# A change to a kernel

A Trainium2 kernel in Tile. Each change is traced through the code before it is run; then its result is given, and at the end why.

## The inputs

From the reference program:

~~~python
D_MODEL = 1024
BATCH = 1
SEQ = 2048
DEPTH = 1
DEC_BATCH = 1
DEC_SEQ = 64
PAST_LEN = 512
CHUNK = 64
D_A = D_MODEL
D_B = D_MODEL
D_MIX = D_A + D_B
CONV_A_W = 3
CONV_B_W = 4
SSM_HEADDIM = 64
SSM_HEADS = D_B // SSM_HEADDIM
SSM_GROUPS = 4
D_STATE = 128
D_XBC = D_B + 2 * SSM_GROUPS * D_STATE
SPLITS = [D_A, D_A, D_A, D_A, D_B, D_XBC, SSM_HEADS]
D_IN_PROJ = sum(SPLITS)
EPS = 1e-5
kernel_name = "hybrid_shortconv_ssd_stream_step"
_first_inputs = setup_inputs
_narrow_inputs = setup_inputs
~~~

The reference program's inputs, by name, type and shape:

~~~text
x_prompt: float32 [1, 2048, 1024]
x_sample: float32 [1, 64, 1024]
state_conv_a: float32 [1, 1, 2, 1024]
state_conv_b: float32 [1, 1, 3, 2048]
state_ssm: float32 [1, 1, 16, 64, 128]
c_prompt: float32 [1, 1024]
c_sample: float32 [1, 1024]
w_mod: float32 [1, 1024, 3072]
b_mod: float32 [1, 3072]
norm_in_w: float32 [1, 1024]
w_in: float32 [1, 1024, 7184]
conv_a_w: float32 [1, 3, 1024]
norm_a_w: float32 [1, 1024]
conv_b_w: float32 [1, 4, 2048]
conv_b_b: float32 [1, 2048]
dt_bias: float32 [1, 16]
a_log: float32 [1, 16]
d_skip: float32 [1, 16]
norm_b_w: float32 [1, 1024]
w_out: float32 [1, 2048, 1024]
norm_f_w: float32 [1024]
~~~

## The kernel

This version passes the check below. Parts that the changes do not touch are left out, as marked.

~~~python
from collections import deque
from contextlib import ExitStack
import concourse.bass as bass
import concourse.tile as tile
from concourse import mybir
from concourse._compat import with_exitstack
F32 = mybir.dt.float32
F32R = mybir.dt.float32r
AF = mybir.ActivationFunctionType
ALU = mybir.AluOpType
D = 1024
NP_TOK = 2048
NS_TOK = 64
NTOK = NP_TOK + NS_TOK
KT = D // 128
NCH = 17
NH = 16
EPS = 1e-5
PASS = ((0, 512, ((0, 512),)), (1024, 544, ((0, 272), (272, 272))))
PRODS = ("A11", "S1", "S2", "S4", "S3", "A12", "A22")
COL_B, COL_C, COL_H, COL_G, COL_Z, COL_X, COL_DT = 0, 1024, 2048, 3072, 4096, 5120, 7168
@with_exitstack
def kernel_body(
    ctx: ExitStack,
# ... lines 25 to 29 left out
):
    nc = tc.nc
    PE, ACT, DVE, POOL, SP = nc.tensor, nc.scalar, nc.vector, nc.gpsimd, nc.sync
# ... lines 33 to 37 left out
    def pool(stack, name, bufs=1, **kw):
        return stack.enter_context(tc.tile_pool(name=name, bufs=bufs, **kw))
# ... lines 40 to 55 left out
    scol = const.tile([128, KT, 2], F32, tag="scol", name="scol")
    bcol = const.tile([128, KT, 2], F32, tag="bcol", name="bcol")
# ... lines 58 to 65 left out
    stats = pool(ctx, "stats", bufs=4)
# ... lines 67 to 76 left out
    def rsqrt_mean(ss, n, out):
        ms = stats.tile([128, 1], F32, tag="ms", name="ms")
        DVE.tensor_scalar(out=ms[:n], in0=ss, scalar1=1.0 / D, scalar2=EPS, op0=ALU.mult, op1=ALU.add)
        POOL.tensor_tensor(out=out, in0=ms[:n], in1=mhalf[:n], op=ALU.pow)
    wo = {}
    def phase_project():
        stack = ExitStack()
        psum = pool(stack, "ps1", bufs=1, space=bass.MemoryType.PSUM, reuse_waits="tile")
        hstack = ExitStack()
        ring = [4, 5, 6, 7]
        def bank(no=None):
            if no is None:
                no = ring.pop(0)
                ring.append(no)
            return psum.tile([128, 512], F32, tag=f"bank{no}", name=f"bank{no}")
        for no in range(8):
            bank(no)
        lp = pool(stack, "lp", bufs=1, reuse_waits="tile")
        hs1 = pool(hstack, "hs1", bufs=1, side="right", reuse_waits="tile")
        carry_b = lp.tile([128, 16, 3], F32, tag="carry_b", name="carry_b")
        carry_a = lp.tile([128, 8, 2], F32, tag="carry_a", name="carry_a")
        wdt = lp.tile([128, 12, 48], F32R, tag="wdt", name="wdt")
        bg, later, now = deque(), deque(), [0]
        def push(cost, fn, tags=(), ready=0):
            bg.append((ready, cost, frozenset(tags), fn))
        def after(fn, tags=(), wait=1):
            later.append((now[0] + wait, frozenset(tags), fn))
        def run_later():
            for _ in range(len(later)):
                item = later.popleft()
                if item[0] <= now[0]:
                    item[2]()
                else:
                    later.append(item)
        def run_bg(credit):
            while bg and credit > 0 and bg[0][0] <= now[0]:
                item = bg.popleft()
                item[3]()
                credit -= item[1]
            return credit
        def flush(tag=None):
            def mine(tags):
                return tag is None or tag in tags
            while True:
                hit = [x for x in later if mine(x[1])]
                if hit:
                    later.remove(hit[0])
                    hit[0][2]()
                elif any(mine(x[2]) for x in bg):
# ... lines 126 to 144 stand in the diff
        raws = [hs1.tile([128, KT, 256], F32, tag=f"raw{i}", name=f"raw{i}") for i in range(2)]
        def load_rows(chunks, rows):
            out = []
            for i, (c, r) in enumerate(zip(chunks, rows)):
                t = row(r, [128, D], "xt")
                n = 128 if c < 16 else 64
                SP.dma_start(out=t[:n], in_=x_prompt[c * 128:c * 128 + 128, :] if c < 16 else x_sample)
                out.append((i * 128, n, t))
            return out
        def x_sums(xs, ss, i0=0, i1=4):
            for i, (off, n, t) in list(enumerate(xs))[i0:i1]:
                for h in range(2):
                    junk = lp.tile([128, 544], F32, tag="junk", name="junk")
                    ACT.activation(out=junk[:n, 0:512], in_=t[:n, h * 512:(h + 1) * 512], func=AF.Square,
                                   accum_out=ss[:n, i, h:h + 1])
        def x_ss():
            return stats.tile([128, 4, 2], F32, tag="ss", name="ss", bufs=2)
        def x_scale(xs, ss):
            w, n = len(xs), xs[0][1]
            ms = stats.tile([128, 4], F32, tag="ms4", name="ms4", bufs=2)
            DVE.tensor_tensor(out=ms[:n, 0:w], in0=ss[:n, 0:w, 0], in1=ss[:n, 0:w, 1], op=ALU.add)
            DVE.tensor_scalar(out=ms[:n, 0:w], in0=ms[:n, 0:w], scalar1=1.0 / D, scalar2=EPS, op0=ALU.mult, op1=ALU.add)
            POOL.tensor_tensor(out=ms[:n, 0:w], in0=ms[:n, 0:w], in1=mhalf[:n].to_broadcast([n, w]), op=ALU.pow)
            for i, (off, m, t) in enumerate(xs):
                DVE.tensor_scalar(out=t[:m], in0=t[:m], scalar1=ms[:m, i:i + 1], scalar2=None, op0=ALU.mult)
        def turn_x(xs, k):
            pt = bank()
            for off, n, t in xs:
                PE.transpose(pt[:, off:off + n], t[:n, k * 128:(k + 1) * 128], ident[:n, :n])
            return pt
        SRC = ((0, 0), (0, 1), (0, 0), (1, 1), None, (1, 0), (1, 0))
        wstate = {}
        def w_load(g):
            if g >= len(work):
                return
            raw = raws[g % 2] = hs1.tile([128, KT, 256], F32, tag=f"raw{g % 2}", name="raw")
            col = work[g][0]
            SP.dma_start(out=raw, in_=w_in[:, col:col + 256].rearrange("(k p) f -> p k f", p=128))
            wstate[g] = {"raw": raw, "w": {}}
        def quarter(raw, i, j):
            return raw[:, 4 * i:4 * i + 4, 128 * j:128 * j + 128]
        def sub(out, a, b):
            DVE.tensor_tensor(out=out, in0=a, in1=b, op=ALU.subtract)
        def w_src(g, j):
            st = wstate[g]
            return st["t3"] if SRC[j] is None else quarter(st["raw"], *SRC[j])
        def w_hi(g, j):
            w = lp.tile([128, 2, 4, 128], F32R, tag=f"w{j}", name=f"w{j}")
            wstate[g]["w"][j] = w
            ACT.copy(out=w[:, 0], in_=w_src(g, j))
        def w_lo(g, j):
            w = wstate[g]["w"][j]
            sub(w[:, 1], w_src(g, j), w[:, 0].bitcast(F32))
            st = wstate[g]
            raw = st["raw"]
            b11, b12, b21, b22 = (quarter(raw, *ij) for ij in ((0, 0), (0, 1), (1, 0), (1, 1)))
            if j == 0:
                st["t3"] = lp.tile([128, 4, 128], F32, tag="t3", name="t3")
                sub(st["t3"], b22, b12)
                sub(b12, b12, b11)
            elif j == 1:
                sub(b11, b22, b12)
            elif j == 5:
                sub(b21, b21, b11)
# ... lines 209 to 214 left out
        def product(p, g, s):
            q = PRODS[s]
            w = wstate[g]["w"][s]
            hi, lo = hq[q]
            for u, (o, n) in enumerate(PASS[p][2]):
                ps = banks[u][{0: "x", 1: "y", 2: "x", 3: "y", 4: "x", 5: "z", 6: "x"}[s]]
                for k in range(4):
                    for i, (a, h) in enumerate(((0, hi), (0, lo), (1, hi))):
                        PE.matmul(ps[:, 0:n], w[:, a, k, :], h[:, k, o:o + n],
                                  start=(s in (0, 1, 5) and k == 0 and i == 0), stop=(k == 3 and i == 2), skip_group_check=True)
        banks = {}
        def open_banks(p, g, s):
            for u in range(len(PASS[p][2])):
                b = banks.setdefault(u, {})
                if s == 0:
                    b["x"] = bank(g % 2 if p == 0 else u)
                elif s == 1:
                    b["y"] = bank(2 if p == 0 else 2 + u)
                elif s == 5:
                    b["z"] = bank(3 if p == 0 else 2 + u)
        keep = {}
        def evac(p, g, s):
            half = PASS[p][1]
            kind = work[g][1]
            if s < 3:
                keep[s] = lp.tile([128, 544], F32, tag=f"keep{s}", name=f"keep{s}")
            for u, (o, n) in enumerate(PASS[p][2]):
                b = banks[u]
                if s < 3:
                    ACT.copy(out=keep[s][:, o:o + n], in_=b["y" if s == 1 else "x"][:, 0:n])
                    continue
                f, ps, other, o2 = {3: (1, "y", 2, o), 4: (1, "x", 1, half + o), 5: (0, "z", 0, o), 6: (0, "x", None, half + o)}[s]
                r = kind["rows"][f]
                for col, m0, m in segs(o2, n, kind["base"], kind["gap"]):
                    if other is None:
                        ACT.copy(out=r[:, col:col + m], in_=b[ps][:, m0:m0 + m])
                    else:
                        DVE.tensor_tensor(out=r[:, col:col + m], in0=b[ps][:, m0:m0 + m],
                                          in1=keep[other][:, o + m0:o + m0 + m], op=ALU.add)
        def spill(dst, t, p, gap):
            c0 = 8 * p
            SP.dma_start(out=dst(c0, c0 + 8, 128), in_=t[:, 0:1024].rearrange("p (c t) -> p c t", t=128))
            if p:
                SP.dma_start(out=dst(16, 17, 64), in_=t[:, 1024 + gap:1088 + gap].rearrange("p (c t) -> p c t", t=64))
        def z_pair(t0):
            kind = {"base": 0, "gap": 0}
            def begin(p):
                kind["rows"] = [row(f, [128, 1088], "z_row") for f in range(2)]
            def done(p, f):
                t, n, r = t0 + f, 2 * PASS[p][1], kind["rows"][f]
                def dst(c0, c1, m):
# ... lines 266 to 272 left out
        def x_pair(t0):
            kind = {"base": 3, "gap": 3}
            def begin(p):
# ... lines 276 to 284 left out
            def done(p, f):
                t, r = t0 + f, kind["rows"][f]
                n = 1091 if p else 1024
                if t < 8:
                    half, slot = t // 4, t % 4
                else:
                    g = (t - 8) % 4
                    half, slot = g // 2, (4 if t < 12 else 6) + g % 2
                def dst(c0, c1, m):
# ... lines 294 to 296 left out
                def first():
# ... lines 298 to 301 left out
                    else:
                        st = stash[:, 0:96].rearrange("p (q s t) -> p q s t", q=2, s=3)
# ... lines 304 to 320 left out
        def a_pairs(t0):
# ... lines 322 to 334 left out
            def h_done(p, f):
# ... lines 336 to 341 left out
                def tap(k):
                    if k == 0:
# ... lines 344 to 346 left out
                        else:
                            st = stash[:, 96:128].rearrange("p (q s t) -> p q s t", q=2, s=2)
# ... lines 349 to 356 left out
            def gb_begin(kind, name):
                def begin(p):
# ... lines 359 to 372 left out
            def dst(f):
# ... lines 374 to 401 left out
        def dt_parts():
# ... lines 403 to 406 left out
            def load():
                held["raw"] = raw = lp.tile([128, 12, NH], F32, tag="dt_raw", name="dt_raw")
                SP.dma_start(out=raw[:, 0:8, :], in_=w_in[:, COL_DT:COL_DT + NH].rearrange("(k p) f -> p k f", p=128))
                POOL.memset(wdt[:, :, 32:48].bitcast(F32), 0.0)
                held["bias"] = stats.tile([128, NH], F32, tag="dtb", name="dtb", bufs=1)
# ... lines 412 to 414 left out
            def split_dt():
                raw = held["raw"]
# ... lines 417 to 419 left out
            def project_dt(p, r):
                half = PASS[p][1]
                dtT = held["dtT"] = row(r, [32, 1088], "dtT")
                for h2, (qa, qb, kb0) in enumerate((("A11", "A12", 4), ("S1", "A22", 8))):
                    for o, n in PASS[p][2]:
                        ps = bank()
                        for i, (q, k0) in enumerate(((qa, 0), (qb, kb0))):
                            hi, lo = hq[q]
# ... lines 428 to 431 left out
            def gather(p):
                dtT, bias = held["dtT"], held["bias"]
# ... lines 434 to 496 left out
        def gate_load(k, r):
            raw = row(r, [128, D], "raw_gate")
            SP.dma_start(out=raw, in_=w_mod.rearrange("(p k) n -> p k n", k=KT)[:, k, 2 * D:3 * D])
            gate_held[k] = raw
        def gate_part(k):
            raw = gate_held.pop(k)
            if k == 0:
                gate_held["no"] = ring.pop(0)
                gate_held["ps"] = bank(gate_held["no"])
            ps = gate_held["ps"]
            for j in range(4):
                PE.matmul(ps[32 * j:32 * j + 2, 0:256], cvec[:, :, k], raw[:, j * 256:(j + 1) * 256],
                          start=(k == 0), stop=(k == KT - 1))
            if k == KT - 1:
                gb = row(4, [128, 256], "gb")
                for j in range(4):
                    q, col = slice(32 * j, 32 * j + 2), slice(j * 256, (j + 1) * 256)
                    SP.dma_start(out=gb[q, 0:256], in_=b_mod[:, 2 * D + j * 256:2 * D + (j + 1) * 256]
                                 .partition_broadcast(2).rearrange("p o n -> p (o n)"))
                    DVE.tensor_tensor(out=gb[q, 0:256], in0=ps[q, 0:256], in1=gb[q, 0:256], op=ALU.add)
                    SP.dma_start(out=g_d[:, col], in_=gb[q, 0:256])
                ring.append(gate_held["no"])
        def load_state():
            it = gate_held["state"] = row(4, [128, 8, 128], "ssm_in")
            SP.dma_start(out=it, in_=state_ssm[0, 0].rearrange("(t e) q n -> (e q) t n", e=2))
        def turn_state():
            it = gate_held["state"]
            ot = row(5, [128, 8, 128], "ssm_t")
            for hf in range(2):
                pt = bank()
                for j in range(4):
                    PE.transpose(pt[:, j * 128:(j + 1) * 128], it[:, 4 * hf + j, :], ident)
                DVE.tensor_copy(out=ot[:, 4 * hf:4 * hf + 4, :], in_=pt.rearrange("p (j t) -> p j t", t=128))
            SP.dma_start(out=s0_d, in_=ot.rearrange("p j t -> p (j t)"))
        def sample_parts():
            c, n, held = 16, NS_TOK, {}
            sq = stats.tile([128, 2, NS_TOK], F32, tag="sqs", name="sqs", bufs=1)
            def load(hf):
                v = [row(2 + i, [128, 1024], f"smp{i}") for i in range(4)]
                xb = held["xb"] = v[0][:, 0:512].rearrange("p (s t) -> p s t", t=n)
                rb = held["rb"] = v[0][:, 512:1024].rearrange("p (h t) -> p h t", t=n)
                st = held["st"] = v[1][:, 0:512]
# ... lines 539 to 546 left out
                SP.dma_start(out=st, in_=s0_d[:, hf * 512:(hf + 1) * 512])
# ... lines 548 to 552 left out
            def decay(hf):
# ... lines 554 to 558 left out
                for h in range(8):
                    ACT.activation(out=rb[:n, h, :], in_=rb[:n, h, :], func=AF.Relu, scale=-1.0,
                                   bias=acum[:n, c, 8 * hf + h:8 * hf + h + 1])
                ACT.activation(out=rb[:n], in_=rb[:n], func=AF.Exp, scale=-1.0)
            def ssd1(hf):
                xb, lt, bc, xd, xe = (held[k] for k in ("xb", "rb", "bc", "xd", "xe"))
                h0 = 8 * hf
                px, pb = bank(), bank()
                px4 = px.rearrange("p (s t) -> p s t", t=128)
                pb4 = pb.rearrange("p (s t) -> p s t", t=128)
                for g in range(2):
                    PE.matmul(pb4[:n, 2 + g, 0:n], xb[:, 4 + g, :], xb[:, 6 + g, :], start=True, stop=True)
                for g in range(2):
                    PE.transpose(pb4[:n, g, :], xb[:, 4 + g, :], ident)
                for j in range(4):
                    PE.transpose(px4[:n, j, :], xb[:, j, :], ident)
                ACT.copy(out=bc[:n, 0:2, :], in_=pb4[:n, 0:2, :])
# ... lines 576 to 584 left out
            def ssd2(hf):
                xb, lt, bc, xd, xe, st = (held[k] for k in ("xb", "rb", "bc", "xd", "xe", "st"))
                py, po, ps = held["p"] = bank(), bank(), bank()
                py4, po4 = (t.rearrange("p (s t) -> p s t", t=128) for t in (py, po))
                for j in range(4):
                    for e in range(2):
                        PE.matmul(py4[64 * e:64 * e + 64, j, 0:n], xd[:n, 2 * j + e, :], lt[:n, 2 * j + e, :],
                                  start=True, stop=True)
                for j in range(4):
                    PE.matmul(po4[:, j, 0:n], st[:, j * 128:(j + 1) * 128], xb[:, 6 + j // 2, :], start=True, stop=True)
                for g in range(2):
                    PE.matmul(ps[:, g * 256:(g + 1) * 256], bc[:n, g, :],
                              xe[:n, 4 * g:4 * g + 4, :].rearrange("p h q -> p (h q)"), start=True, stop=True)
            def join(hf):
                xb, et, zt, st = (held[k] for k in ("xb", "et", "zt", "st"))
# ... lines 600 to 602 left out
                for j in range(4):
                    DVE.scalar_tensor_tensor(out=xb[:, j, :], in0=xb[:, j, :], scalar=dcol[:, 4 * hf + j:4 * hf + j + 1],
                                             in1=py4[:, j, 0:n], op0=ALU.mult, op1=ALU.add)
                DVE.tensor_tensor(out=et, in0=po4[:, :, 0:n], in1=et, op=ALU.mult)
                DVE.tensor_tensor(out=y, in0=y, in1=et, op=ALU.add)
                DVE.tensor_tensor(out=zt, in0=y, in1=zt, op=ALU.mult)
                DVE.tensor_tensor(out=st.rearrange("p (h q) -> p h q", q=64), in0=st.rearrange("p (h q) -> p h q", q=64),
                                  in1=cdec[:, c, h0:h0 + 8].unsqueeze(2).to_broadcast([128, 8, 64]), op=ALU.mult)
                DVE.tensor_tensor(out=st, in0=ps, in1=st, op=ALU.add)
                SP.dma_start(out=vb_d[:, 4 * hf:4 * hf + 4, :], in_=zt)
                ACT.activation(out=et, in_=zt, func=AF.Square)
                DVE.tensor_reduce(out=sq[:, hf, :], in_=et.rearrange("p s t -> p t s"), axis=mybir.AxisListType.X, op=ALU.add)
            def store(hf):
                pt = bank()
                for j in range(4):
                    PE.transpose(pt[:, j * 128:(j + 1) * 128], held["st"][:, j * 128:(j + 1) * 128], ident)
                ACT.copy(out=held["ot"], in_=pt)
                SP.dma_start(out=ssm_s[0, 0].rearrange("(t e) q n -> (e q) t n", e=2)[:, 4 * hf:4 * hf + 4, :],
                             in_=held["ot"].rearrange("p (j t) -> p j t", t=128))
                if hf:
                    pr = bank()
                    for i in range(2):
                        PE.matmul(pr[:n, 0:1], sq[:, i, :], ones[:, 0:1], start=(i == 0), stop=(i == 1))
                    rsqrt_mean(pr[:n, 0:1], n, rbs[:n])
            return load, decay, ssd1, ssd2, join, store
# ... lines 628 to 653 stand in the diff
        def sample_x():
            xin["s"] = load_rows([16], [2])
            xin["ss"] = x_ss()
            x_sums(xin["s"], xin["ss"])
        def sample_h():
            (off, n, t), = xin["s"]
            pt = bank()
            for k in range(KT):
                PE.transpose(pt[:, k * 64:(k + 1) * 64], t[:n, k * 128:(k + 1) * 128], ident[:n, :n])
            o = row(3, [128, KT, 64], "h_s")
            for k in range(KT):
                ACT.activation(out=o[:, k, :], in_=pt[:, k * 64:(k + 1) * 64], func=AF.Identity,
                               scale=scol[:, k, 1:2], bias=bcol[:, k, 1:2])
            store_h(o, 0, 1024, 64)
        hook(22, 5, sample_x)
        hook(23, 0, lambda: x_scale(xin["s"], xin["ss"]))
        hook(23, 2, sample_h)
        def group_load(gi):
            xin[gi] = load_rows(range(8 + 4 * gi, 12 + 4 * gi), range(2, 6))
            xin[gi, "ss"] = x_ss()
        def group_turn(gi, j):
            o = row(6 + j % 2, [128, 2, 512], "h_g")
            for i in range(2):
                k = 2 * j + i
                pt = turn_x(xin[gi], k)
                ACT.activation(out=o[:, i, :], in_=pt, func=AF.Identity, scale=scol[:, k, 0:1], bias=bcol[:, k, 0:1])
            store_h(o, 2 * j, 512 * gi, 512)
        for gi, (gl, gt) in enumerate(((24 * 7, 25 * 7), (25 * 7 + 4, 26 * 7 + 3))):
            hook(gl // 7, gl % 7, lambda gi=gi: group_load(gi))
            for i in range(2):
                hook((gt - 3 + i) // 7, (gt - 3 + i) % 7, lambda gi=gi, i=i: x_sums(xin[gi], xin[gi, "ss"], 2 * i, 2 * i + 2))
            hook((gt - 1) // 7, (gt - 1) % 7, lambda gi=gi: x_scale(xin[gi], xin[gi, "ss"]))
            for j in range(4):
                hook((gt + j) // 7, (gt + j) % 7, lambda gi=gi, j=j: group_turn(gi, j))
        def temp(r, name, k0, o):
            ts = []
            for i in range(2):
                t = row(r + i, [128, 2, 544], name)
                SP.dma_start(out=t, in_=hs_d[:, k0 + 2 * i:k0 + 2 * i + 2, o:o + 544])
                ts.append(t)
# ... lines 694 to 699 left out
        def put(q, ts):
            hi, lo = h_tile(q, 544)
            for i in range(2):
                split(ts[i], hi[:, 2 * i:2 * i + 2, :], lo[:, 2 * i:2 * i + 2, :])
        def second(s):
            a, b, c = tm["a"], tm["b"], tm.get("c")
            if s == 1:
                for i in range(2):
                    DVE.tensor_tensor(out=b[i], in0=b[i], in1=c[i], op=ALU.add)
                tm["c"] = temp(6, "t_a12", 4, 0)
            elif s == 2:
                for i in range(2):
                    sub(b[i], b[i], a[i])
            elif s == 3:
                for i in range(2):
                    sub(b[i], c[i], b[i])
            elif s == 4:
                b = tm["b"] = temp(4, "t_a21", 0, 544)
                for i in range(2):
                    sub(a[i], a[i], b[i])
            elif s == 6:
                tm["b"] = temp(4, "t_a22", 4, 544)
            q = PRODS[s]
            put(q, {"A11": tm["a"], "S1": b, "S2": b, "S4": b, "S3": a, "A12": c, "A22": tm["b"]}[q])
        hook(27, 0, second_in)
        for s in range(7):
            hook((27 * 7 + s + 1) // 7, (s + 1) % 7, lambda s=s: second(s))
        hook(30, 0, lambda: dt_project(1, 2))
        hook(30, 2, lambda: dt_gather(1))
        hook(30, 4, lambda: dt_softplus(3))
        hook(31, 2, lambda: dt_decays(3))
        hook(31, 4, lambda: dt_turn(4))
        sample = sample_parts()
        for hf, at in ((0, 48 * 7), (1, 49 * 7 + 5)):
            for fn, d in zip(sample, (0, 2, 4, 6, 8, 10)):
                hook((at + d) // 7, (at + d) % 7, lambda fn=fn, hf=hf: fn(hf))
        mods = ExitStack()
        mp = pool(mods, "mp", bufs=2, side="right", reuse_waits="tile")
        rows = mp.tile([128, 128], F32, tag="rows", name="rows", bufs=1)
        irow = mp.tile([80, 128], F32, tag="irow", name="irow", bufs=1)
        cpad = mp.tile([128, KT, 32], F32, tag="cpad", name="cpad", bufs=1)
        SP.dma_start(out=cst, in_=consts)
# ... lines 742 to 748 stand in the diff
            ps = bank()
            for kk in range(KT):
                for j in range(4):
                    raw = pieces[half + 2 * (j // 2)][kk // 2]
                    PE.matmul(ps[32 * j:32 * j + 32, 0:256], cpad[:, kk, :],
                              raw[:, kk % 2, 256 * (j % 2):256 * (j % 2) + 256], start=(kk == 0), stop=(kk == KT - 1))
            mrow = mp.tile([128, 256], F32, tag="mrow", name="mrow")
            ACT.copy(out=mrow, in_=ps[:, 0:256])
            pm = bank()
            for i in range(2):
                PE.transpose(pm[:, i * 128:(i + 1) * 128], mrow[:, i * 128:(i + 1) * 128], ident)
            m = stats.tile([128, 2, 4, 2], F32, tag="mcol", name="mcol", bufs=1)
            for i in range(2):
                DVE.tensor_copy(out=m[:, :, i::2, :],
                                in_=pm[:, i * 128:(i + 1) * 128].rearrange("p (a b q) -> p a b q", a=2, q=32)[:, :, :, 0:2])
            ks = slice(4 * half, 4 * half + 4)
            for a, col in ((0, bcol), (1, scol)):
                bm = ini[:, 64 + 8 * a + 4 * half:68 + 8 * a + 4 * half].unsqueeze(2).to_broadcast([128, 4, 2])
                DVE.tensor_tensor(out=col[:, ks, :], in0=m[:, a], in1=bm, op=ALU.add)
            nin = par[:, 120 + 4 * half:124 + 4 * half].unsqueeze(2).to_broadcast([128, 4, 2])
            DVE.scalar_tensor_tensor(out=scol[:, ks, :], in0=scol[:, ks, :], scalar=1.0, in1=nin, op0=ALU.add, op1=ALU.mult)
        pieces = {g: [None] * 4 for g in range(4)}
        small = []
        o = 0
        for ap in (conv_a_w[0], norm_a_w, conv_b_w[0], conv_b_b, norm_b_w, norm_in_w):
            n = ap.shape[0] * ap.shape[1] // 128
            small.append((rows[o:o + n, :], tile_rows(ap)))
            o += n
        small.append((irow[0:16, :], tile_rows(state_conv_a[0, 0])))
        small.append((irow[16:64, :], tile_rows(state_conv_b[0, 0])))
        small.append((irow[64:80, :], tile_rows(b_mod)[0:16, :]))
        def load_mods(half):
            for j in range(4):
                for g in (half, half + 2):
                    pieces[g][j] = load_piece(g, j)
                    for _ in range(min(2, len(small))):
                        dst, src = small.pop(0)
                        SP.dma_start(out=dst, in_=src)
        ring[:] = list(range(8))
# ... lines 788 to 868 stand in the diff
            if j >= 4:
                sub(src, src, quarter(raw, 0, j - 4))
            w = wstate[last]["w"][j] = lp.tile([128, 2, 4, 128], F32R, tag=f"w{j}", name=f"w{j}")
            split(src, w[:, 0], w[:, 1])
        def last_pair():
            w, units = wstate[last]["w"], PASS[1][2]
            pss = {(f, h): [bank(2 * (f + 2 * h) + u) for u in range(2)] for h in range(2) for f in range(2)}
            for q, h, js in (("S1", 1, (0, 1)), ("A22", 1, (4, 5)), ("A12", 0, (2, 3)), ("A11", 0, (0, 1))):
                hi, lo = hq[q]
                for f, j in enumerate(js):
                    for u, (o, n) in enumerate(units):
                        for k in range(4):
                            for i, (a, x) in enumerate(((0, hi), (0, lo), (1, hi))):
                                PE.matmul(pss[f, h][u][:, 0:n], w[j][:, a, k, :], x[:, k, o:o + n],
                                          start=(q in ("A12", "S1") and k == 0 and i == 0),
                                          stop=(q in ("A11", "A22") and k == 3 and i == 2))
            hstack.close()
            p1 = mix["sp1"] = pool(ctx, "sp1", side="right", reuse_waits="tile")
            state = mix["state"] = p1.tile([128, 2, 512], F32, tag="state", name="state")
            prefetch(0, 0)
            tails = [p1.tile([128, D], F32, tag="lt", name="wo_raw", bufs=2) for _ in range(2)]
            p1.tile([128, 8, 128], F32, tag="xb", name="xb_", bufs=2)
            wop = pool(ctx, "wop", side="right", reuse_waits="tile")
# ... lines 892 to 896 left out
            def load_o(k):
                raw_o[k] = lp.tile([128, D], F32, tag=homes[k], name="wo_raw") if homes[k] else tails.pop(0)
                SP.dma_start(out=raw_o[k], in_=w_out[k * 128:(k + 1) * 128, :])
            va = mix["va"] = state[:, 1, :].rearrange("p (s t) -> p s t", t=NS_TOK)
            ends = [as_[3][3][1]["last"](f) for f in range(2)]
            def evac_last(h, sample):
                for f in range(2):
                    for u, (o, n) in enumerate(units):
                        ends[f][0](pss[f, h][u], 544 * h + o, n, sample)
            for k in range(5):
                load_o(k)
            for k in range(12):
                split_wo(k, raw_o.pop(k))
                if k + 5 < 8 or 5 <= k <= 8:
                    load_o(k + 5 if k < 3 else k + 3)
                if k == 4:
                    decay(0, 0)
                    prefetch(0, 1)
                    SP.dma_start(out=va[:, 0:6, :], in_=va_d[16, :, 0:6, 0:NS_TOK])
                if k == 6:
                    decay(0, 1)
                if k == 8:
                    evac_last(1, True)
                    evac_last(1, False)
            evac_last(0, False)
            for f in range(2):
# ... lines 923 to 929 stand in the diff
                now[0] = 7 * g + s
                open_banks(p, g, s)
                product(p, g, s)
                run_later()
                if s == 1:
                    w_load(g + 2)
                if s == 2:
                    work[g][1]["begin"](p)
                tg, tj = (g, 6) if s == 0 else (g + 1, s - 1)
                if tg < last:
# ... lines 940 to 947 stand in the diff
                if tg < last:
                    w_lo(tg, tj)
                elif s > 0:
                    last_w(s - 1)
                evac(p, g, s)
                if s == 4:
                    work[g][1]["done"](p, 1)
                if s == 6:
                    work[g][1]["done"](p, 0)
        flush()
        last_pair()
        stack.close()
    mix = {}
    loads, held, vb_of = {}, {}, {}
    def split_wo(k, raw):
        hi, lo = wo[k]
        nw = na_w(k) if k < 8 else nb_w(k - 8)
        ACT.activation(out=hi, in_=raw, func=AF.Copy, scale=nw)
        DVE.scalar_tensor_tensor(out=lo, in0=raw, scalar=nw, in1=hi.bitcast(F32), op0=ALU.mult, op1=ALU.subtract)
    def ntok(c):
        return 128 if c < 16 else 64
    def prefetch(c, hf):
        p = mix["sp1"]
        xb = p.tile([128, 8, 128], F32, tag="xb", name="xb", bufs=2)
# ... lines 972 to 975 left out
    def prefetch_z(c, hf):
        zt = mix["sp"].tile([128, 4, 128], F32, tag="zt", name="zt", bufs=2)
        SP.dma_start(out=zt, in_=z_d[c, :, hf * 4:hf * 4 + 4, :])
        loads[c, hf].append(zt)
    def decay(c, hf):
        h0, rb = hf * 8, loads[c, hf][1]
        lt = mix["sp1"].tile([128, 8, 128], F32, tag="lt", name="lt", bufs=2)
        for h in range(8):
            ACT.activation(out=lt[:, h, :], in_=rb[:, h, :], func=AF.Relu, scale=-1.0, bias=acum[:, c, h0 + h:h0 + h + 1])
        ACT.activation(out=lt, in_=lt, func=AF.Exp, scale=-1.0)
        held[c, hf] = lt
    def phase_mix():
        stack = ExitStack()
        psum = pool(stack, "ps2", bufs=5, space=bass.MemoryType.PSUM, reuse_waits="tile")
        sp = mix["sp"] = pool(stack, "sp", bufs=1, reuse_waits="tile")
        def bank(tag):
            return psum.tile([128, 512], F32, tag=tag, name=tag, bufs=5 if tag == "sd" else 3)
# ... lines 993 to 996 left out
        def prefetch_x(c):
            xr = sp.tile([128, D], F32, tag="xr", name="xr", bufs=2)
# ... lines 999 to 1009 left out
        def ssd1(c, hf):
            h0, xb, lt = hf * 8, loads[c, hf][0], held[c, hf]
            px, pb = bank("sd"), bank("sd")
            px4 = px.rearrange("p (s t) -> p s t", t=128)
            pb4 = pb.rearrange("p (s t) -> p s t", t=128)
            for g in range(2):
                PE.matmul(pb4[:, 2 + g, :], xb[:, 4 + g, :], xb[:, 6 + g, :], start=True, stop=True)
            for g in range(2):
                PE.transpose(pb4[:, g, :], xb[:, 4 + g, :], ident)
            for s in range(4):
                PE.transpose(px4[:, s, :], xb[:, s, :], ident)
# ... lines 1021 to 1023 left out
            ACT.copy(out=bc[:, 0:2, :], in_=pb4[:, 0:2, :])
# ... lines 1025 to 1034 left out
        def ssd2(c, hf):
            xb = loads[c, hf][0]
            lt, et, bc, xd, xe = held[c, hf]
            py, ps = bank("sd"), bank("sd")
            py4 = py.rearrange("p (s t) -> p s t", t=128)
            po4 = None
            for j in range(4):
                for e in range(2):
                    PE.matmul(py4[64 * e:64 * e + 64, j, :], xd[:, 2 * j + e, :], lt[:, 2 * j + e, :], start=True, stop=True)
            if c:
                po4 = bank("sd").rearrange("p (s t) -> p s t", t=128)
                for j in range(4):
                    PE.matmul(po4[:, j, :], state[:, hf, j * 128:(j + 1) * 128], xb[:, 6 + j // 2, :], start=True, stop=True)
            for g in range(2):
                PE.matmul(ps[:, g * 256:(g + 1) * 256], bc[:, g, :],
                          xe[:, 4 * g:4 * g + 4, :].rearrange("p h q -> p (h q)"), start=True, stop=True)
            held[c, hf] = et, py4, po4, ps
        def join1(c, hf):
            xb = loads[c, hf][0]
            et, py4, po4, ps = held[c, hf]
            yt = sp.tile([128, 4, 128], F32, tag="yt", name="yt", bufs=2)
            for j in range(4):
                DVE.scalar_tensor_tensor(out=yt[:, j, :], in0=xb[:, j, :], scalar=dcol[:, 4 * hf + j:4 * hf + j + 1],
                                         in1=py4[:, j, :], op0=ALU.mult, op1=ALU.add)
            if c:
                DVE.tensor_tensor(out=et, in0=po4, in1=et, op=ALU.mult)
                DVE.tensor_tensor(out=yt, in0=yt, in1=et, op=ALU.add)
            held[c, hf] = yt, ps
        def join2(c, hf):
# ... lines 1064 to 1068 left out
            st = state[:, hf, :]
# ... lines 1070 to 1147 left out
        for k, tag, bufs in ((12, "xr", 2), (13, "xr", 2), (14, "gate", 1), (15, "nf", 1)):
# ... lines 1149 to 1192 left out
        tail = sp.tile([128, 128], F32, tag="yt", name="tail", bufs=2)
        ACT.copy(out=tail, in_=pt[:, 0:128])
# ... lines 1195 to 1275 left out
def kernel(**inputs):
# ... lines 1277 to 1284 left out
    for name, a in [(n, _np.ascontiguousarray(inputs[n])) for n in _INS] + [("consts", consts)]:
        arrays[f"in_{name}_dram"] = a
        args.append(nc.dram_tensor(f"in_{name}_dram", a.shape, _mybir.dt.from_np(a.dtype), kind="ExternalInput").ap())
    for i, shape in enumerate(_OUTS):
        args.append(nc.dram_tensor(f"out_{i}_dram", shape, _mybir.dt.float32, kind="ExternalOutput").ap())
# ... lines 1290 to 1293 left out
~~~

## The check

Each version is built for the chip and then run in the instruction-level simulator with its race detector on. The run must end, and the outputs must be finite and agree with the reference within bounds. A version can fail by a data race, a semaphore race, a deadlock, NaN or inf, wrong values, a read of memory that it has not written, or a refusal by the build. The simulator fills memory that was never written with NaN and refuses most reads of bytes that still belong to an earlier tile. Tile gives a tile its slot at its first write; tiles of one tag take their slots in the order in which the code first writes them, while other ready work may be reordered; a deadlock over slots is found when the kernel is built. The race detector takes semaphore waits and drains, with what follows from them, as order. Queue order serves between TensorE's matmuls and transposes, except in the row-tile case below; on another engine it does not order a compute instruction's write after an earlier compute instruction's read, whatever the distance. It also counts as data races, when nothing orders them, two engines on one PSUM bank and 32-partition quadrant, reads included; two matmuls from different row tiles of one tiling mode into one bank and quadrant; and two Pool instructions in which different Q7 cores both read or both write the same 16 partitions, the cores being counted from each operand's start partition. A wait on an engine's compute instruction covers its earlier compute instructions. Most reads of SBUF or PSUM bytes last written under another tensor's name are refused, padding included.

## Change 1, to the kernel above

~~~diff
--- before.py
+++ after.py
@@ -126,19 +126,19 @@
                     bg.popleft()[3]()
                 else:
                     return
-        def row(i, shape, name):
+        def row(i, shape, name, dtype=F32):
             flush(i)
-            return (hs1 if 2 <= i <= 5 else lp).tile(shape, F32, tag=f"row{i}", name=name)
+            return (hs1 if 2 <= i <= 5 else lp).tile(shape, dtype, tag=f"row{i}", name=name)
         hq = {}
         def h_tile(q, half):
-            p = hs1 if q in ("A11", "A12", "A22") else hs2[0]
-            hq[q] = [p.tile([128, 4, half], F32R, tag=f"{kind}{q}", name=f"{kind}{q}") for kind in ("hi", "lo")]
+            hq[q] = [home[q].tile([128, 4, half], F32R, tag=f"{kind}{q}", name=f"{kind}{q}") for kind in ("hi", "lo")]
             return hq[q]
         def split(src, hi, lo):
             ACT.copy(out=hi, in_=src)
             DVE.tensor_tensor(out=lo, in0=src, in1=hi.bitcast(F32), op=ALU.subtract)
-        hs2 = []
+        home = {}
         for q in ("A22", "A12", "A11"):
+            home[q] = hs1
             h_tile(q, 544)
         for i in (0, 1, 6, 7, 2, 3, 4, 5):
             row(i, [128, 1094], f"row{i}_")
@@ -628,26 +628,27 @@
         zs = [z_pair(2 * i) for i in range(4)]
         xs_ = [x_pair(2 * i) for i in range(8)]
         as_ = [a_pairs(2 * i) for i in range(4)]
-        mixed = []
+        mixed = [[], []]
         for g in range(2):
             for i in range(4):
-                mixed += [xs_[4 * g + i], as_[g][i]]
+                mixed[0] += [as_[g][i], xs_[4 * g + i]]
+                mixed[1] += [xs_[4 * g + i], as_[g][i]]
         tail = as_[2] + as_[3]
-        work = [zs[0]] + mixed + tail + zs[1:] + zs + mixed + tail
+        work = [zs[0]] + mixed[0] + tail + zs[1:] + zs + mixed[1] + tail
         NP0 = 28
         hooks = {}
         def hook(g, s, fn):
             hooks.setdefault((g, s), []).append(fn)
         dt_load, dt_split, dt_project, dt_gather, dt_softplus, dt_decays, dt_turn = dt_parts()
         for k in range(8):
-            hook(17 + k // 2, 1 + 3 * (k % 2), lambda k=k: gate_load(k, 2 + k % 2))
-            hook(17 + k // 2 + (k % 2), 6 if k % 2 == 0 else 2, lambda k=k: gate_part(k))
+            hook(18 + k // 2, 1 + 3 * (k % 2), lambda k=k: gate_load(k, 2 + k % 2))
+            hook(18 + k // 2 + (k % 2), 6 if k % 2 == 0 else 2, lambda k=k: gate_part(k))
         hook(16, 3, dt_load)
         hook(17, 0, dt_split)
         hook(18, 3, lambda: dt_project(0, 5))
         hook(18, 5, lambda: dt_gather(0))
-        hook(21, 3, load_state)
-        hook(22, 1, turn_state)
+        hook(22, 3, load_state)
+        hook(23, 1, turn_state)
         xin = {}
         def store_h(t, k0, o, n):
             SP.dma_start(out=hs_d[:, k0:k0 + t.shape[1], o:o + n], in_=t[:, :, 0:n])
@@ -742,7 +743,7 @@
         for s, cv in enumerate((c_prompt, c_sample)):
             SP.dma_start(out=cvec[:, s, :], in_=cv.rearrange("o (p k) -> p (o k)", k=KT))
         def load_piece(g, j):
-            t = mp.tile([128, 2, 512], F32, tag="praw", name="praw", bufs=14)
+            t = mp.tile([128, 2, 512], F32, tag="praw", name="praw", bufs=8)
             SP.dma_start(out=t, in_=w_mod.rearrange("(p k) n -> p k n", k=KT)[:, 2 * j:2 * j + 2, g * 512:(g + 1) * 512])
             return t
         def mod_half(half, pieces):
@@ -788,81 +789,144 @@
         POOL.memset(ones, 1.0)
         POOL.memset(mhalf, -0.5)
         POOL.memset(cpad, 0.0)
+        stg_stack = ExitStack()
+        stg = pool(stg_stack, "stg", bufs=1, reuse_waits="tile")
+        stage = {q: stg.tile([128, 4, 512], F32, tag=f"st{q}", name=f"st{q}") for q in ("A11", "A21", "A12", "A22")}
         first = [load_rows(range(4), range(4)), load_rows(range(4, 8), range(4, 8))]
+        load_mods(0)
         w_load(0)
-        load_mods(0)
-        load_mods(1)
-        w_load(1)
         DVE.tensor_copy(out=cpad[:, :, 0:2], in_=cvec.rearrange("p s k -> p k s"))
-        stage = {q: hs1.tile([128, 4, 512], F32, tag=tag, name=f"st{q}")
-                 for q, tag in (("A11", "hiA12"), ("A12", "hiA22"), ("A21", "loA12"))}
-        def st(q, k):
-            return stage[q][k // 2][:, k % 2, :] if q in ("A22", "S") else stage[q][:, k, :]
         for h, xs in enumerate(first):
             ss = x_ss()
             x_sums(xs, ss)
             x_scale(xs, ss)
-            pts = []
-            if h:
-                stage["A22"] = [row(2 + i, [128, 2, 512], "stA22") for i in range(2)]
             for k in range(KT):
                 pt = turn_x(xs, k)
-                dst = st(("A11", "A12", "A21", "A22")[2 * h + k // 4], k % 4)
+                dst = stage[("A11", "A12", "A21", "A22")[2 * h + k // 4]][:, k % 4, :]
                 if k % 2:
                     ACT.copy(out=dst, in_=pt)
                 else:
                     DVE.tensor_copy(out=dst, in_=pt)
-        for j in range(6):
-            w_hi(0, j)
-            w_lo(0, j)
         pt = bank()
         PE.transpose(pt[:, 0:128], rows, ident)
         PE.transpose(pt[:, 128:208], irow, ident[0:80, 0:80])
         DVE.tensor_copy(out=par, in_=pt[:, 0:128])
         DVE.tensor_copy(out=ini, in_=pt[:, 128:208])
-        def modulate(q, k, eng):
+        plain = {g: {} for g in range(2)}
+        def plain_w(g, j):
+            tag = (j, (4, 5, 6, 3)[j])[g]
+            w = plain[g][j] = lp.tile([128, 2, 4, 128], F32R, tag=f"w{tag}", name=f"w{tag}")
+            split(quarter(wstate[g]["raw"], j // 2, j % 2), w[:, 0], w[:, 1])
+        def block(q, k):
             kk = k + (4 if q in ("A12", "A22") else 0)
-            t = st(q, k)
-            if eng is ACT:
-                ACT.activation(out=t, in_=t, func=AF.Identity, scale=scol[:, kk, 0:1], bias=bcol[:, kk, 0:1])
-            else:
-                DVE.tensor_scalar(out=t, in0=t, scalar1=scol[:, kk, 0:1], scalar2=bcol[:, kk, 0:1], op0=ALU.mult, op1=ALU.add)
+            t = stage[q][:, k, :]
+            hi, lo = (x[k // 2][:, k % 2, :] for x in rows21) if q == "A21" else (x[:, k, :] for x in hq[q])
+            def step():
+                if q in ("A21", "A12"):
+                    ACT.activation(out=t, in_=t, func=AF.Identity, scale=scol[:, kk, 0:1], bias=bcol[:, kk, 0:1])
+                else:
+                    DVE.tensor_scalar(out=t, in0=t, scalar1=scol[:, kk, 0:1], scalar2=bcol[:, kk, 0:1], op0=ALU.mult, op1=ALU.add)
+            return step, t, hi, lo
+        def run(tasks):
+            held = None
+            for step, t, hi, lo in tasks + [(None,) * 4]:
+                if step:
+                    step()
+                    ACT.copy(out=hi, in_=t)
+                if held:
+                    DVE.tensor_tensor(out=held[2], in0=held[0], in1=held[1].bitcast(F32), op=ALU.subtract)
+                held = (t, hi, lo) if step else None
+        def plain_product(g, q, j):
+            i, f = j // 2, j % 2
+            c = 2 * (q in ("A21", "A22")) + f
+            if i == 0:
+                plain[g]["ps", c] = bank(4 * g + c)
+            ps = plain[g]["ps", c]
+            w = plain[g][j]
+            for k in range(4):
+                hi, lo = (x[k // 2][:, k % 2, :] for x in rows21) if q == "A21" else (x[:, k, :] for x in hq[q])
+                for n, (a, x) in enumerate(((0, hi), (0, lo), (1, hi))):
+                    PE.matmul(ps, w[:, a, k, :], x, start=(i == 0 and k == 0 and n == 0), stop=(i == 1 and k == 3 and n == 2))
+            if i:
+                ACT.copy(out=work[g][1]["rows"][f][:, 512 * (c // 2):512 * (c // 2) + 512], in_=ps)
+        plain_w(0, 0)
         mod_half(0, pieces)
-        hi, lo = h_tile("A11", 512)
-        for k in range(4):
-            modulate("A11", k, DVE)
-            modulate("A21", k, DVE)
-        for k in range(4):
-            split(st("A11", k), hi[:, k, :], lo[:, k, :])
+        load_mods(1)
+        w_load(1)
+        for q in ("A11", "A12", "A22"):
+            h_tile(q, 512)
+        run([block("A11", k) for k in range(4)])
+        plain_product(0, "A11", 0)
+        plain_w(0, 1)
+        plain_product(0, "A11", 1)
+        rows21 = [[row(4 + 2 * n + i, [128, 2, 512], "a21", F32R) for i in range(2)] for n in range(2)]
+        run([block("A21", k) for k in range(4)])
+        plain_product(0, "A21", 0)
+        plain_product(0, "A21", 1)
+        plain_w(0, 2)
+        plain_w(0, 3)
         mod_half(1, pieces)
         mods.close()
-        hs2.append(pool(hstack, "hs2", bufs=1, side="right", reuse_waits="tile"))
-        for q in ("S1", "S2", "S4", "S3"):
+        w_load(2)
+        for q in ("S1", "S2"):
+            home[q] = home.get("S1") or pool(hstack, "hs2", bufs=1, side="right", reuse_waits="tile")
+        for q in ("S2", "S1"):
             h_tile(q, 544)
         ring[:] = [4, 5, 6, 7]
-        stage["S"] = [row(4 + i, [128, 2, 512], "stS") for i in range(2)]
-        for k in range(4):
-            modulate("A22", k, DVE)
-            modulate("A12", k, ACT)
-        def first_in(s):
-            q = PRODS[s]
-            hi, lo = h_tile(q, 512)
+        plain_w(1, 0)
+        plain_w(1, 1)
+        plain_product(1, "A11", 0)
+        plain_product(1, "A11", 1)
+        run([block(q, k) for q in ("A12", "A22") for k in range(4)])
+        work[0][1]["begin"](0)
+        for q in ("A12", "A22"):
+            for j in (2, 3):
+                plain_product(0, q, j)
+        plain_w(1, 2)
+        plain_w(1, 3)
+        w_load(3)
+        for j in (0, 1):
+            plain_product(1, "A21", j)
+        for f in range(2):
+            work[0][1]["done"](0, f)
+        S = [row(2 + i, [128, 2, 512], "stS") for i in range(2)]
+        S3 = [row(6 + i, [128, 2, 512], "stS3") for i in range(2)]
+        def sum_task(q, k):
+            t = (S3 if q == "S3" else S)[k // 2][:, k % 2, :]
+            a, b, op = {"S1": (stage["A21"][:, k, :], stage["A22"][:, k, :], ALU.add),
+                        "S2": (t, stage["A11"][:, k, :], ALU.subtract),
+                        "S4": (stage["A12"][:, k, :], t, ALU.subtract),
+                        "S3": (stage["A11"][:, k, :], stage["A21"][:, k, :], ALU.subtract)}[q]
+            def step():
+                DVE.tensor_tensor(out=t, in0=a, in1=b, op=op)
+            return step, t
+        def first_w(j):
+            w_hi(2, j)
+            w_lo(2, j)
+        for q in ("S1", "S2"):
+            h_tile(q, 512)
+            run([sum_task(q, k) + tuple(x[:, k, :] for x in hq[q]) for k in range(4)])
+            first_w(0 if q == "S1" else 1)
+        first_w(2)
+        work[1][1]["begin"](0)
+        for q in ("A12", "A22"):
+            for j in (3, 2):
+                plain_product(1, q, j)
+        now[0] = 14
+        run_later()
+        for q in ("S4", "S3"):
             for k in range(4):
-                S = st("S", k)
-                if q == "S1":
-                    DVE.tensor_tensor(out=S, in0=st("A21", k), in1=st("A22", k), op=ALU.add)
-                elif q == "S2":
-                    sub(S, S, st("A11", k))
-                elif q == "S4":
-                    sub(S, st("A12", k), S)
-                elif q == "S3":
-                    S = st("A21", k)
-                    sub(S, st("A11", k), S)
-                else:
-                    S = st(q, k)
-                split(S, hi[:, k, :], lo[:, k, :])
-        first_in(1)
-        first_in(2)
+                sum_task(q, k)[0]()
+        stg_stack.close()
+        for q in ("S3", "S4"):
+            home[q] = home.get("S3") or pool(hstack, "hs3", bufs=1, side="right", reuse_waits="tile")
+            h_tile(q, 544)
+        for q in ("S4", "S3"):
+            h_tile(q, 512)
+            t = S if q == "S4" else S3
+            run([(lambda: None, t[k // 2][:, k % 2, :]) + tuple(x[:, k, :] for x in hq[q]) for k in range(4)])
+        for j in (3, 4, 5):
+            first_w(j)
         def last_w(j):
             raw = wstate[last]["raw"]
             src = quarter(raw, *((0, 0), (0, 1), (1, 0), (1, 1), (1, 0), (1, 1))[j])
@@ -923,7 +987,7 @@
                 ends[f][1]()
         credit = 0.0
         last = len(work) - 1
-        for g in range(last):
+        for g in range(2, last):
             p = int(g >= NP0)
             slot_us = 2.75 if p == 0 else 3.05
             for s in range(7):
@@ -940,8 +1004,6 @@
                     w_hi(tg, tj)
                 for fn in hooks.get((g, s), ()):
                     fn()
-                if g == 0 and s < 4:
-                    first_in(s + 3)
                 cost = (W_COST[tj] if tg < last else 0.7) + (0.7 if 3 <= s <= 5 else 0.0) + (0.2 if p and s >= 3 else 0.0)
                 credit = min(credit + slot_us - cost, slot_us)
                 credit = run_bg(credit)
~~~

### Trace

1. The diff, in order.
- `row` takes a dtype. `h_tile` picks its pool from `home[q]`, replacing the fixed hs1/hs2 choice.
- `mixed` becomes two lists; pass 0 now puts `as_` before `xs_`. The gate hooks move from group 17 to 18, and the state hooks from 21 and 22 to 22 and 23.
- Tag `praw` goes from 14 to 8 bufs.
- A pool `stg` with four [128, 4, 512] F32 tiles replaces stage tiles held in hs1 tags.
- `plain_w`, `block`, `run` and `plain_product` are new. `plain_product` takes PSUM tags `bank{4*g+c}` by number.
- `load_mods(1)` and `w_load(1)` move after `mod_half(0)`. `mod_half(1)` now stands after four plain products of group 0.
- hs2 holds S1 and S2 only; hs3, opened after `stg` closes, holds S3 and S4.
- The main loop starts at g = 2, and the `first_in` call is gone.

2. `row` and the lists. `rows21` asks for F32R [128, 2, 512], 4096 bytes, in tags row4 to row7, which are sized for [128, 1094] F32, 4376 bytes. It fits. `work` has 28 pass-0 groups: 1 + 16 + 8 + 3 = 28, and `NP0 = 28` agrees.

3. Space in the preamble. A `praw` tile is 2*512*4 = 4096 bytes, so six fewer bufs free 24 KiB and `stg` adds 4*8192 = 32 KiB. The mods pool is now about 32 + 0.5 + 0.5 + 1 + 2 = 36 KiB; with `stg` that is about 68 KiB. The old hs2 held eight tiles of 4*544*4 = 8704 bytes, 68 KiB in the same region after mods closed. The new hs2 is 34 KiB beside 32 KiB of `stg`, then 34 + 34 KiB with hs3 once `stg` is closed. No peak clearly exceeds the former one.

4. Modulation pieces. Do eight bufs suffice? `load_mods(0)` loads g = 0 and 2 for j = 0 to 3, eight tiles. `mod_half(0)` reads all eight, and only then does `load_mods(1)` ask for eight more. `small` has nine entries, and up to two go with each of eight loads, so `rows` and `irow` are filled before their transposes. This closes.

5. Weights. `plain_w(0, j)` uses tags w0 to w3; `plain_w(1, j)` uses w4, w5, w6, w3. The shared w3 is written for group 1 after `plain_product(0, "A22", 3)`, its last reader. `w_load(2)` reuses raw0 after `plain_w(0, 3)` has read it. `w_load(3)` reuses raw1 after `plain_w(1, 3)`. No cycle appears here.

6. The PSUM ring in the preamble. `ring[:] = list(range(8))` comes just before the hunk, and `bank()` does `no = ring.pop(0)` and `ring.append(no)`. Two x halves of `KT` = 8 `turn_x` calls take 16 banks, two full rotations, so the ring begins at 0 again. The following `pt = bank()` takes bank 0 for the `rows`/`irow` transposes. The ring is now 1, 2, 3, 4, 5, 6, 7, 0.

7. `mod_half(0, pieces)` takes `ps = bank()` = bank1 and `pm = bank()` = bank2. The ring starts at 3. `bank(no)` with an explicit number skips the pop, so the plain products leave it there.

8. Plain products of group 0, with `c = 2 * (q in ("A21", "A22")) + f`:
- ("A11", 0): i = 0, f = 0, c = 0, opens bank0.
- ("A11", 1): c = 1, opens bank1; `mod_half(0)`'s `ps` has its `ACT.copy` earlier in the code.
- ("A21", 0): c = 2, opens bank2, last used as `pm` and already read by `DVE.tensor_copy`.
- ("A21", 1): c = 3, opens bank3.
With i = 0 nothing is evacuated: the copy stands under `if i:`. Four tiles stay open, each half a contraction.

9. Question: does `mod_half(1)` land on one of them? Its `ps = bank()` pops 3. That is `psum.tile(..., tag="bank3")` in a pool of bufs=1, and the tag's only slot holds `plain[0]["ps", 3]`. `pm` takes bank4, which is free.

10. When is the earlier bank3 tile finished? Its remaining accessors are the matmuls of `plain_product(0, "A22", 3)` (i = 1, f = 1, c = 3) and the `ACT.copy` into `rows[1]`. They are written after `mod_half(1)`, in the loop `for q in ("A12", "A22")`. The slot is released only when every accessor of the old tile is done, and `mod_half(1)`'s first matmul into `ps` is the new tile's first write, needing that slot.

11. Could the scheduler move the second half of the product ahead of `mod_half(1)`? Those matmuls read `hq["A22"]`, written by `run([block(q, k) for q in ("A12", "A22") ...])`. The A22 step applies `scalar1=scol[:, kk, 0:1]` and `scalar2=bcol[:, kk, 0:1]` with `kk = k + 4`, that is columns 4 to 7. `ks = slice(4 * half, 4 * half + 4)` shows that those columns are written by `mod_half(1)` alone, through `mrow`, a copy of the blocked `ps`. So bank3's old tile waits for A22's modulation, which waits for `mod_half(1)`, which waits for bank3. Every link of the cycle but the last, the wait for the slot, is true data dependence, and tiles of one tag take their slots in the order in which the code first writes them, so no reordering by the scheduler breaks it.

12. Check of the count, since everything hangs on it. The preamble's printed lines that call `bank()` are `turn_x`, the `rows` transpose and `mod_half`, with one `ps` and one `pm` per half. `load_rows`, `x_sums`, `x_scale` and `w_load` call none, and `flush` inside `row` meets empty queues at that point. 16 + 1 + 2 = 19 pops, and 19 mod 8 = 3. Bank 3 stands.

13. Remaining places, briefly. `begin(0)` of group 0 precedes the first evacuation into `rows`. Group 1 uses banks 4 to 7, after `pm` on bank4. `home["S1"]` is set before S2 looks it up, and likewise S3 before S4. The S2 sum reads S1's `t` in place on one engine in program order, and `run` copies hi and subtracts lo before that tile changes. None of these comes ahead of step 11.

14. Forecast: the slot cycle on tag `bank3` exists on every schedule and is found while the kernel is built, before any value or race could show. The expected result is a deadlock.

Verdict before the run: it deadlocks (chance of passing: 4 in 100).

### Result

The version deadlocked.

~~~text
DeadlockException: Deadlock detected!
Tile bank3_499 (needed by I-500, InstMatmult from kernel.py::754) is waiting for a slot of tag 'bank3' (without tag= or offset=, a tile's tag is its name) of pool 'ps1' (bufs=1); all of that tag's slots are held by bank3_480.
Tile raw_669 (needed by I-670, InstDMACopy from kernel.py::182) is waiting for a slot of tag 'raw1' of pool 'hs1' (bufs=1); all of that tag's slots are held by raw_402.
If the tiles on a line above must be live at the same time, raise bufs= for their tag or give some of them another tag.
  line 1352, in kernel: with _tile.TileContext(nc) as tc:
~~~

## Trying a fix

Steps 8 to 12 found this: bank3_480, the `ps` of `plain_product(0, "A21", 1)`, holds the slot that bank3_499, the `ps` in `mod_half(1)`, needs. The raw_669 line is `w_load(3)` waiting behind raw_402, a consequence of the same stall. The repair must put both second-half modulation banks outside tags bank0 to bank3.

~~~diff
--- before.py
+++ after.py
@@ -866,4 +866,5 @@
         plain_w(0, 2)
         plain_w(0, 3)
+        ring[:] = [4, 5, 6, 7]
         mod_half(1, pieces)
         mods.close()
~~~

`mod_half(1)` now takes bank4 and bank5, whose earlier x tiles are already copied out, and group 1 opens banks 4 to 7 only afterwards. Group 0 keeps banks 0 to 3, so the cycle is gone and raw1 can be released. The later reset keeps the ring's order for the main loop. The remaining risk lies in the left-out `begin` and `done` bodies, whose rows might collide with `S` or `S3`, or in a race that the deadlock hid. Chance of passing: 78 in 100.

The patched version passed the check.

The run confirms that the patch cures the fault for the check; the patched version was not run on a chip. It adds no order between instructions by hand and gives up no part of the change. The "must" in the sentence on the repair is too strong: delaying `plain_product(0, "A21", 1)` past `mod_half(1)` would also break the cycle. The forecast calls the `begin` bodies left out, but `z_pair`'s is printed: `kind["rows"] = [row(f, [128, 1088], "z_row") for f in range(2)]`.

## Why change 1 failed

The deciding rule is that a PSUM tag with one slot cannot give it to a new tile while the old tile still has a use that depends on the new one. It comes from `bufs=1` in pool `ps1` and from the message.

Before the change, no product was open across `mod_half(1, pieces)`, so the rotating ring could pass over every bank there. The patch sets the ring to banks 4 to 7 before that call as well, and the later reset stays.

On a chip. The build stops while the instructions are being ordered, so no program exists and nothing reaches a chip.

The trace in hindsight. Steps 8 to 12 decided it, and they hold. Step 5 found no cycle in the weights themselves, and the pass bears that out: the raw1 wait went away with the bank3 cycle, with no change to a weight tag. The pass of the patched version also shows that space, the remaining slots and the later sums, treated in steps 3, 5 and 13, hold for the check. The number of `a_pairs` entries in step 2 rests on left-out lines, checked there only through `NP0 = 28`.

To carry over. When a change keeps accumulation tiles open under fixed bank tags across code that draws banks from a rotating list, count the draws and check that none lands on an open tag whose last use depends on that code.
